# A change to a kernel

A Trainium2 kernel in raw Bass. Each change is traced through the code before it is run; then its result is given, and at the end why.

## The inputs

From the reference program:

~~~python
D_MODEL = 1024
BATCH = 1
SEQ = 512
DEPTH = 4
DEC_BATCH = 8
DEC_SEQ = 1
PAST_LEN = 4096
PAGE_SIZE = 128
N_MIXERS = 3
N_SCONV_LAYERS = (DEPTH + 2) // 3
N_RWKV_LAYERS = (DEPTH + 1) // 3
N_GLA_LAYERS = DEPTH // 3
CONV_W = 3
RMS_EPS = 1e-6
N_MOD = 6
RWKV_HEAD = 64
RWKV_HEADS = D_MODEL // RWKV_HEAD
RWKV_DECAY_LORA = 64
RWKV_A_LORA = 64
RWKV_GATE_LORA = 128
RWKV_GN_EPS = 64e-5
GLA_HEADS = 4
GLA_DK_TOTAL = D_MODEL // 2
GLA_DV_TOTAL = D_MODEL
GLA_DK = GLA_DK_TOTAL // GLA_HEADS
GLA_DV = GLA_DV_TOTAL // GLA_HEADS
GLA_GATE_RANK = 16
GLA_GATE_NORMALIZER = 16.0
GLA_CHUNK = 64
D_FF = ((8 * D_MODEL // 3 + 127) // 128) * 128
kernel_name = 'hybrid_sconv_rwkv7_gla_convffn_adaln_step'
~~~

The reference program's inputs, by name, type and shape:

~~~text
x_prompt: float32 [1, 512, 1024]
x_sample: float32 [8, 1, 1024]
state_conv_a: float32 [2, 8, 2, 1024]
state_shift_b: float32 [1, 8, 1024]
state_wkv_b: float32 [1, 8, 16, 64, 64]
state_gla_c: float32 [1, 8, 4, 128, 256]
state_conv_ffn: float32 [4, 8, 2, 2816]
c_prompt: float32 [1, 1024]
c_sample: float32 [8, 1024]
ada_w: float32 [4, 1024, 6144]
ada_b: float32 [4, 6144]
norm_g: float32 [4, 4, 1024]
sconv_w_in: float32 [2, 1024, 3072]
sconv_conv_w: float32 [2, 3, 1024]
sconv_w_out: float32 [2, 1024, 1024]
rwkv_mu: float32 [1, 6, 1024]
rwkv_w_rkv: float32 [1, 3, 1024, 1024]
rwkv_w0: float32 [1, 1024]
rwkv_w1: float32 [1, 1024, 64]
rwkv_w2: float32 [1, 64, 1024]
rwkv_a0: float32 [1, 1024]
rwkv_a1: float32 [1, 1024, 64]
rwkv_a2: float32 [1, 64, 1024]
rwkv_g1: float32 [1, 1024, 128]
rwkv_g2: float32 [1, 128, 1024]
rwkv_k_k: float32 [1, 1024]
rwkv_k_a: float32 [1, 1024]
rwkv_r_k: float32 [1, 16, 64]
rwkv_lnx_w: float32 [1, 1024]
rwkv_lnx_b: float32 [1, 1024]
rwkv_w_o: float32 [1, 1024, 1024]
gla_w_in: float32 [1, 1024, 3072]
gla_wa1: float32 [1, 1024, 16]
gla_wa2: float32 [1, 16, 512]
gla_ba: float32 [1, 512]
gla_onorm_g: float32 [1, 256]
gla_w_o: float32 [1, 1024, 1024]
ffn_w_up: float32 [4, 1024, 5632]
ffn_conv_w: float32 [4, 3, 2816]
ffn_conv_b: float32 [4, 2816]
ffn_w_down: float32 [4, 2816, 1024]
~~~

## The kernel

This version passes the check below. Parts that the changes do not touch are left out, as marked.

~~~python
import math
from contextlib import ExitStack
import concourse.bass as bass
from concourse import mybir
F32 = mybir.dt.float32
F32R = mybir.dt.float32r
ALU = mybir.AluOpType
ACT = mybir.ActivationFunctionType
AX = mybir.AxisListType
P = 128
D = 1024
TP = 512
NS = 8
T = TP + NS
HALF = T // 2
KT = D // P
# ... lines 17 to 24 left out
HD = 64
NCH = TP // HD
RWKV_GN_EPS = 64e-5
DECAY = -math.exp(-0.5)
LEVELS = (2, 4, 8, 16, 32)
GH = 4
GDV = 256
# ... lines 32 to 44 left out
def ds(i, n):
    return bass.ds(i, n)
def trunk_kernel(nc, A, O, depth):
    ctx = ExitStack()
    with ctx:
        cursor = [(nc.sbuf_base + 63) // 64 * 64]
        def at(name, shape, dt, offset):
            return nc.alloc_sbuf_tensor_at(name, shape, dt, offset=offset)
# ... lines 53 to 60 left out
        u_off = cursor[0]
# ... lines 62 to 67 left out
        w_raw_at = cursor[0]
        w_raw = sb("w_raw", [P, 2, KT, P])
        w_hi_at = cursor[0]
        w_hi = sb("w_hi", [P, 2, KT, P], F32R)
        w_lo = sb("w_lo", [P, 2, KT, P], F32R)
# ... lines 73 to 79 left out
        ident = sb("ident", [P, P])
        ones = sb("ones", [P, QUAD])
        eps_col = sb("eps_col", [P, 1])
        std_at = cursor[0]
# ... lines 84 to 97 left out
        head_ident = sb("head_ident", [P, HD])
        up_masks = sb("up_masks", [P, 1 + len(LEVELS), P])
        eps_gn = sb("eps_gn", [P, 1])
        sum_cols = sb("sum_cols", [P, 3 * QUAD - 1])
        tile_cols, head_cols = sum_cols[:, 0:2 * QUAD - 1], sum_cols[:, QUAD + 1:3 * QUAD - 1]
# ... lines 103 to 109 stand in the diff
        slab_bytes = KT * T * 4
        def slab(name, i, dt=F32):
            return at(name, [P, KT, T], dt, big_off + i * slab_bytes)
        xb_hi, xb_lo = slab("xb_hi", 0, F32R), slab("xb_lo", 1, F32R)
        rw_G, rw_kk, rw_b = slab("rw_G", 0), slab("rw_kk", 1), slab("rw_b", 2)
        rw_u, rw_r, rw_k = slab("rw_u", 2), slab("rw_r", 3), slab("rw_k", 4)
        rw_y, proj_b = rw_kk, rw_G
        gate_off = gate_at
        rw_v = at("rw_v", [P, KT, T], F32, gate_off)
# ... lines 119 to 123 left out
        xf = at("xf", [P, 2, T], F32, std_at)
# ... lines 125 to 127 left out
        lora2 = at("lora2", [HD, 2, D], F32, u_off + slab_bytes)
        gn_tmp = slab("gn_tmp", 0)
# ... lines 130 to 140 stand in the diff
            d = {"ZR": at(f"bd_ZR{q}", [P, 4, P], F32, o)}
            for i, nm in enumerate(("B", "K", "Bh", "Kh", "Em")):
# ... lines 143 to 145 left out
        sc = [at(f"sc{q}", [P, 4, SCW], F32, w_raw_at + q * 5120) for q in range(2)]
        mmt = at("mmt", [P, 4, P], F32, w_raw_at + 10240)
# ... lines 148 to 152 left out
        head_up = at("head_up", [P, 1 + len(LEVELS), HD], F32, std_at + 2048)
# ... lines 154 to 188 left out
        bank = [ctx.enter_context(nc.psum_tensor(f"bank{i}", [P, 512], F32)) for i in range(8)]
        tile_ps = [(bank[0], bank[1]), (bank[2], bank[3])]
# ... lines 191 to 194 left out
        def sem(name):
            return ctx.enter_context(nc.semaphore(name))
        consts_ready = sem("consts_ready")
# ... lines 198 to 204 left out
        lo_done = sem("lo_done")
        block_done = sem("block_done")
# ... lines 207 to 240 left out
        dve_step = sem("dve_step")
# ... lines 242 to 262 left out
        lora_loaded, zw_done, za_done = sem("lora_loaded"), sem("zw_done"), sem("za_done")
        sig_w, sig_a = sem("sig_w"), sem("sig_a")
# ... lines 265 to 273 stand in the diff
        ct_ready, t1_mm, t1_ready, d_mm, mmt_ready = (sem("ct_ready"), sem("t1_mm"), sem("t1_ready"), sem("d_mm"),
                                                      sem("mmt_ready"))
# ... lines 276 to 361 left out
        def _(sp):
            for t in range(4):
                sp.dma_start(x_rows[:, t, :], A["x_prompt"][0, t * P:(t + 1) * P, :]).then_inc(rows_loaded, 16)
            def load_block(n, s, src):
                sp.wait_ge(lo_done, n + 1)
                nk = src.shape[1]
                m = src.shape[2]
                sp.dma_start(w_raw[:, s, 0:nk, 0:m], src).then_inc(w_loaded[s], 16)
            def load_ada(a, s, l, t):
                sp.wait_ge(ada_used, a + 1)
                kh = slice(s * (KT // 2), (s + 1) * (KT // 2))
                src = A["ada_w"][l].rearrange("(k p) c -> p k c", p=P)[:, kh, ds((t - s) * P, 2 * P)]
                sp.dma_start(ada_raw[:, s, :, :], src).then_inc(ada_loaded[s], 16)
            def load_state(q, src):
                sp.wait_ge(st_turned, q + 1)
                sp.dma_start(st_in[0:2 * NS, q_par, :], src).then_inc(st_loaded[q_par], 16)
# ... lines 378 to 384 left out
            for p in plan:
# ... lines 386 to 399 left out
                elif p["kind"] == "rproj":
                    for k, src in enumerate((A["rwkv_w1"][j], A["rwkv_a1"][j], A["rwkv_g1"][j][:, 0:HD],
                                             A["rwkv_g1"][j][:, HD:2 * HD])):
                        if k == 2:
                            sp.wait_ge(block_done, n0 + 2)
# ... lines 405 to 412 left out
                    sp.wait_ge(block_done, n0 + 28 + 2)
# ... lines 414 to 428 left out
                elif p["kind"] == "out":
                    if l % 3 == 1:
                        sp.wait_ge(srow_turned, 8)
# ... lines 432 to 475 left out
        def _(pool):
# ... lines 477 to 504 left out
            for hh in range(2):
# ... lines 506 to 511 left out
                pstep(pool.affine_select(out=head_ident[rs, :], in_=head_ident[rs, :], compare_op=ALU.not_equal, fill=1.0,
                                         base=0, pattern=[[-1, HD]], channel_multiplier=1))
# ... lines 514 to 660 left out
        def _(act):
# ... lines 662 to 724 left out
            for p in plan:
# ... lines 726 to 779 left out
                elif p["kind"] == "rproj":
                    act.wait_ge(shift_turned, 2)
                    act.activation(shift_rows[:, 0:512], bank[6][0:NSEQ, :], ACT.Copy)
                    act.activation(shift_rows[:, 512:D], bank[7][0:NSEQ, :], ACT.Copy).then_inc(urows_copied, 1)
                    act.wait_ge(urows_copied, 1)
                    act.dma_start(O["shift_b_prompt"][0], shift_rows[0:1, :]).then_inc(shift_out, 16)
                    act.dma_start(O["shift_b_sample"][0], shift_rows[1:NSEQ, :]).then_inc(shift_out, 16)
                    def mix_high(o):
                        hi = u_hi if o % 2 == 0 else xb_hi
                        if o == 2:
                            act.wait_ge(block_done, n0 + 1 + 2)
                        elif o == 3:
                            act.wait_ge(block_done, n0 + 2 + 2)
                        elif o >= 4:
                            act.wait_ge(block_done, n0 + 4 + KT * (o - 4) + 2)
                        for k in range(KT):
                            act.wait_ge(mixed, KT * o + k + 1)
                            act.activation(hi[:, k, :], mix_tile(KT * o + k), ACT.Copy).then_inc(xhi_done, 1)
                    def lora_tile(n, s, dst, func):
                        act.wait_ge(block_done, n + 3)
                        act.activation(dst[:, 0:HALF], tile_ps[s][0][0:HD, 0:HALF], func)
                        act.activation(dst[:, HALF:T], tile_ps[s][1][0:HD, 0:HALF], func).then_inc(tile_free[s], 1)
# ... lines 802 to 838 left out
                elif p["kind"] == "gproj":
                    def gate_rank(n, s):
                        act.wait_ge(block_done, n + 3)
# ... lines 842 to 864 left out
                elif p["kind"] == "gla":
                    act.wait_ge(block_done, n0 + 2)
# ... lines 867 to 874 left out
                    act.activation(g_e[:, :, :], g_e[:, :, :], ACT.Exp, scale=-1.0).then_inc(ggate_done, 1)
# ... lines 876 to 878 left out
                    act.activation(g_dec[:, :, :], g_z[:, :, TP:T], ACT.Exp).then_inc(ggate_done, 1)
                    act.wait_ge(gargs_ready, G_SUM)
                    act.activation(g_end[:, :, :], g_G[:, :, GC - 1:TP:GC], ACT.Exp).then_inc(gexp_done, 1)
                    act.activation(g_e[:, :, 0:TP], g_G[:, :, :], ACT.Exp).then_inc(gexp_done, 1)
                    act.wait_ge(gargs_ready, G_TAIL)
                    act.activation(g_z[:, :, 0:TP], g_z[:, :, 0:TP], ACT.Exp).then_inc(gexp_done, 1)
# ... lines 885 to 889 left out
                    for n in range(2 * NGC):
                        act.wait_ge(g_turned, G_K + n + 1)
                        act.activation(g_Vt[:, n // 2, (n % 2) * 512:(n % 2 + 1) * 512], bank[4 + n % 4][:, :],
                                       ACT.Copy).then_inc(g_copied, 1)
# ... lines 894 to 904 left out
                    for lvl in range(len(G_LEVELS)):
                        act.wait_ge(g_pool_done, lvl + 1)
                        z = (g_z2, g_z)[lvl % 2][:, :, 0:TP]
                        act.activation(z, z, ACT.Exp).then_inc(gexp_done, 1)
# ... lines 909 to 922 left out
                    act.dma_start(O["gla_c_prompt"][0, 0].rearrange("h k v -> k h v"), g_S[:, :, :]).then_inc(gS_out, 16)
# ... lines 924 to 931 left out
                    for k in range(KT):
                        act.wait_ge(gon_done, k + 2)
                        act.activation(u_hi[:, k, :], prod[:, k % 2, :], ACT.Copy).then_inc(yhi_done, 1)
                    act.wait_ge(gS_out, 16)
# ... lines 936 to 941 stand in the diff
                            act.wait_ge(done, k + 1)
                            for half in range(2):
# ... lines 944 to 949 stand in the diff
                        act.activation(tmp8[:, k % 2, :], rw_k[:, k, :], ACT.Square, scale=vec("rwkv_k_k", k))\
                           .then_inc(ksq_done, 1)
# ... lines 952 to 992 stand in the diff
                            act.activation(tok[:, :, n * HD:(n + 1) * HD],
                                           bank[bk][:, 0:4 * HD].rearrange("p (i t) -> p i t", i=4), ACT.Copy).then_inc(tok_ready, 1)
                    def scan_step(c, q, one_more, two_more):
                        w = 2 * c + q
                        for lvl in range(len(LEVELS)):
                            for g in range(2):
                                act.wait_ge(t1_mm, 10 * w + 2 * lvl + g + 1)
                                act.activation(t1[:, 2 * g:2 * g + 2, :],
                                               bank[2 * g][:, 0:2 * HD].rearrange("p (i t) -> p i t", i=2),
                                               ACT.Copy).then_inc(t1_ready, 1)
                            if lvl == 0:
                                act.wait_ge(rhs_mm, w + 1)
                                act.activation(rhs_sb[:, :, :], bank[4][:, 0:4 * HD].rearrange("p (i t) -> p i t", i=4),
                                               ACT.Copy).then_inc(rhs_ready, 1)
# ... lines 1007 to 1010 left out
                        act.activation(uu[:, :, :], bank[5][:, 0:4 * HD].rearrange("p (i t) -> p i t", i=4), ACT.Copy)\
                           .then_inc(uu_ready, 1)
                        act.wait_ge(y_mm, w + 1)
                        act.activation(rw_y[:, 4 * q:4 * q + 4, ds(HD * c, HD)],
                                       bank[6][:, 0:4 * HD].rearrange("p (i t) -> p i t", i=4), ACT.Copy)\
                           .then_inc(y_ready, 1)
                        if one_more:
# ... lines 1018 to 1029 stand in the diff
                    act.wait_ge(wkv_copied, 1)
                    for hh in range(2):
                        rs = slice(hh * HD, (hh + 1) * HD)
                        act.dma_start(O["wkv_b_prompt"][0, 0].rearrange("(j a) v k -> a v j k", a=2)[hh],
                                      wkv_out[rs, :, :]).then_inc(wkv_out_done, 16)
                    act.wait_ge(st_updated, 2 * NCH + 2)
                    for k in range(KT):
# ... lines 1037 to 1041 left out
                        act.activation(gn_tmp[:, k % 2, :], rw_y[:, k, :], ACT.Square).then_inc(csq_done, 1)
# ... lines 1043 to 1045 left out
                    for k in range(KT):
                        act.wait_ge(gated, k + 1)
                        act.activation(u_hi[:, k, :], gated_sb[:, k % 2, :], ACT.Copy).then_inc(yhi_done, 1)
# ... lines 1049 to 1066 left out
                elif p["kind"] == "up":
                    act.activation(warm[:, :], eps_col[:, :], ACT.Silu)
                    def hidden_tile(it, e, ahead):
# ... lines 1070 to 1074 left out
                        act.wait_ge(block_done, n + 3)
# ... lines 1076 to 1080 left out
                        act.sem_inc(tile_free[0], 1)
# ... lines 1082 to 1117 left out
            for k in range(5):
                act.wait_ge(y_turned, 2 * k + 1)
                n = P if k < 4 else NS
                act.activation(y_rows[0:n, k, 0:512], bank[(2 * k) % 8][0:n, :], ACT.Copy).then_inc(y_left, 1)
# ... lines 1122 to 1124 left out
        def _(pe):
            all_ones = ones[:, 0:1].to_broadcast([P, P])
            pe.wait_ge(consts_ready, 3)
# ... lines 1128 to 1142 left out
            for s in (block_done, st_turned, tail_turned):
                pe.sem_inc(s, 2)
            pe.sem_inc(ada_used, 2 + GT)
# ... lines 1146 to 1150 left out
            def ada_tile(ah, s, t, first=False):
                pe.wait_ge(ada_loaded[s], 16 * (ah - GT // 2) + 16)
                if s == 0 and not first:
                    fold_pair(ah - GT // 2 - 1, t - 2)
                for k in range(KT // 2):
                    mm = pe.matmul(acc_ps[k * QUAD:(k + 1) * QUAD, 0:2 * P], cT[:, s * (KT // 2) + k, :],
                                   ada_raw[:, s, k, :], start=(s == 0), stop=(s == 1))
# ... lines 1158 to 1175 stand in the diff
                pe.wait_ge(lo_done, n + 4)
                pe.wait_ge(us_ready, pre)
                for k in range(KT):
                    pe.wait_ge(uhi_done, ready[1] + k + 1)
                    for s in range(2):
                        for i, w in enumerate((w_hi, w_lo)):
# ... lines 1182 to 1185 left out
                    for s in range(2):
# ... lines 1187 to 1189 left out
                        if k == KT - 1:
                            mm.then_inc(block_done, 1)
            def turn_state(q, qh, e):
                pe.wait_ge(st_loaded[e], 16 * qh + 16)
                pe.wait_ge(st_placed, q + 1)
                pe.transpose(st_ps[:, 0:P], st_in[:, e, :], ident[:, :]).then_inc(st_turned, 1)
            def turn_tail(q, e):
                pe.wait_ge(tail_copied, q + 3)
                pe.wait_ge(rows_copied, q + 1)
                pe.transpose(tail_ps[0:2 + NS, 0:P], tail[:, e, :], ident[:, :]).then_inc(tail_turned, 1)
# ... lines 1200 to 1259 left out
            for p in plan:
# ... lines 1261 to 1343 left out
                elif p["kind"] == "gla":
# ... lines 1345 to 1410 left out
                    for c in range(NGC):
# ... lines 1412 to 1415 left out
                        for g in range(2):
                            if c >= 2:
                                pe.wait_ge(go_copied, 2 * (c - 2) + g + 1)
                            for i in range(4):
                                hd, half = 2 * g + i // 2, i % 2
                                o = bank[g + 2 * (c % 2)][:, i * P:(i + 1) * P]
                                vs = slice(hd * GDV + half * P, hd * GDV + (half + 1) * P)
# ... lines 1423 to 1437 left out
                            .then_inc(gss_mm, 1)
                    for hd in range(GH):
# ... lines 1440 to 1445 stand in the diff
                            pe.wait_ge(tile_free[slot], t0 // 2 + 1)
                            if k:
                                pe.wait_ge(sig, k)
                            for half in range(2):
                                mm = pe.matmul(tile_ps[slot][half][:, 0:HALF], lora2[:, slot, k * P:(k + 1) * P],
                                               t_lora[:, slot, half * HALF:(half + 1) * HALF], start=True, stop=True)
# ... lines 1452 to 1455 left out
                    pe.wait_ge(sig_a, KT)
                    pe.wait_ge(sig_w, KT)
# ... lines 1458 to 1482 stand in the diff
                            mm = pe.matmul(out(rs), left(rs), right(rs), start=start, stop=stop)
                        return mm
# ... lines 1485 to 1504 left out
                    def scan_step(c, q):
# ... lines 1506 to 1508 left out
                        for lvl in range(len(LEVELS)):
                            for g in range(2):
                                pe.wait_ge(ct_ready, 10 * w + 2 * lvl + g + 1)
                                pe.wait_ge(mmt_ready, 12 * w + 2 * lvl + g + 1)
# ... lines 1513 to 1525 left out
                                mm.then_inc(rhs_mm, 1)
                                pe.wait_ge(tok_ready, 3 * w + 3)
# ... lines 1528 to 1533 stand in the diff
                                    pe.wait_ge(rhs_ready, w + 1)
# ... lines 1535 to 1552 left out
                        for i in range(4):
                            if i % 2 == 0:
                                pe.wait_ge(mmt_ready, 12 * w + 11 + i // 2)
# ... lines 1556 to 1577 left out
                        scores_of_keys(0, 0, i)
                    pe.wait_ge(scores_masked, 4)
# ... lines 1580 to 1594 stand in the diff
                        if k < KT:
                            if k:
                                pe.wait_ge(centred, k)
                            for half in range(2):
                                mm = pe.matmul(tile_ps[0][half][:, 0:HALF], pair_ones[:, :],
                                               rw_y[:, k, half * HALF:(half + 1) * HALF], start=True, stop=True)
# ... lines 1601 to 1625 left out
                elif p["kind"] == "out":
                    xh, xl, ready, r0 = p["x"]
# ... lines 1628 to 1679 left out
        def _(dve):
            step = [0]
            base = [0]
            def link(ins):
                step[0] += 1
                ins.then_inc(dve_step, 1)
                dve.wait_ge(dve_step, base[0] + step[0])
# ... lines 1687 to 1699 left out
            for s in (small_copied, tile_free[0], tile_free[1]):
                dve.sem_inc(s, 1)
            dve.wait_ge(x_copied, X0 + KT)
            for k in range(KT):
                dve.sem_inc(h_ready, 1)
# ... lines 1705 to 1741 left out
            def conv3(q, e, name, row0, m, ft):
# ... lines 1743 to 1746 left out
                dve.scalar_tensor_tensor(conv[:, e, 0:CWD], gate[:, e, 2:2 + CWD], w[2], conv[:, e, 0:CWD],
                                         ALU.mult, ALU.add).then_inc(conv_done, 1)
                dve.wait_ge(conv_done, q + 3)
            def times_tile(e, slot, t_after):
                dve.tensor_tensor(prod[:, e, 0:HALF], conv[:, e, 0:HALF], tile_ps[slot][0][:, 0:HALF], ALU.mult)
                dve.tensor_tensor(prod[:, e, HALF:TP], conv[:, e, HALF:TP], tile_ps[slot][1][:, 0:TP - HALF], ALU.mult)
                dve.tensor_tensor(prod[:, e, TP:T], conv[:, e, TP + 2:CWD:3], tile_ps[slot][1][:, TP - HALF:HALF],
                                  ALU.mult).then_inc(tile_free[slot], 1)
# ... lines 1755 to 1765 left out
            for p in plan:
# ... lines 1767 to 1796 left out
                elif p["kind"] == "post":
# ... lines 1798 to 1803 left out
                    for k in range(KT + 1):
                        if k < KT:
                            step[0] += 1
                            times_rstd(proj_x[:, k, :], proj_x[:, k, :]).then_inc(dve_step, 1)
                        if k:
                            dve.wait_ge(dve_step, base[0] + step[0] - (k < KT))
                            dve.scalar_tensor_tensor(h[:, k - 1, 0:TP], proj_x[:, k - 1, 0:TP],
                                                     mod[:, 2 * KT + k - 1, 0:1], h[:, k - 1, 0:TP], ALU.mult,
                                                     ALU.add).then_inc(h_ready, 1)
                elif p["kind"] == "sconv":
                    j = l // 3
                    b, s, PER = base[0], step[0], 2 * 3
                    with dve.Fori(0, p["iters"]) as it:
                        loop_steps(PER, it)
                        for e in range(2):
                            q, m, n, k = q0 + 2 * it + e, 2 * it + e, n0 + 6 * it + 3 * e, 3 * e
                            dve.wait_ge(tile_free[k % 2], t0 // 2 + 3 * it + k // 2 + 2)
                            dve.wait_ge(block_done, n + 4)
# ... lines 1822 to 1826 left out
                            dve.tensor_tensor(gate[:, e, TP + 4:GW:3], csb[:, e, TP:T],
                                              tile_ps[sl][1][:, TP - HALF:HALF], ALU.mult).then_inc(gate_ready, 1)
                            dve.wait_ge(gate_ready, q + 1)
                            dve.sem_inc(tile_free[sl], 1)
                            conv3(q, e, "sconv_conv_w", j * 3 * KT, m, KT)
                            dve.wait_ge(block_done, n + 5)
# ... lines 1833 to 1837 left out
                elif p["kind"] == "rproj":
# ... lines 1839 to 1847 left out
                    for o, i in enumerate((1, 4, 5, 0, 2, 3)):
                        for k in range(KT):
# ... lines 1850 to 1858 left out
                            dve.scalar_tensor_tensor(mix_tile(m), rw_d[:, k, :], vec("rwkv_mu", i * KT + k),
                                                     rw_u[:, k, :], ALU.mult, ALU.add).then_inc(mixed, 1)
# ... lines 1861 to 1866 left out
                elif p["kind"] == "gla":
# ... lines 1868 to 1896 left out
                    dve.sem_inc(gS_ready, 1)
# ... lines 1898 to 1921 left out
                    def sample(b):
# ... lines 1923 to 1931 left out
                        dve.sem_inc(gvb_used, 1)
# ... lines 1933 to 1955 left out
                    for k in range(KT):
# ... lines 1957 to 1960 left out
                        for cols, r in spread_parts(k // 2 % 2):
                            ins = dve.scalar_tensor_tensor(prod[:, k % 2, cols], g_og[:, k, cols],
                                                           vec("gla_onorm_g", k % 2), r, ALU.mult, ALU.mult)
                        ins.then_inc(gon_done, 1)
# ... lines 1965 to 1970 stand in the diff
                    link(dve.memset(tmp8[:, 5, 0:TP:HD], 0.0))
                    for k in range(KT):
                        dve.wait_ge(sig_w, k + 1)
                        link(dve.tensor_scalar(rw_G[:, k, :], rw_G[:, k, :], DECAY, None, ALU.mult))
                        link(dve.tensor_tensor_scan(tmp8[:, 6 + k % 2, 0:TP], tmp8[:, 5, 0:TP], rw_G[:, k, 0:TP], 0.0,
                                                    ALU.mult, ALU.add))
                        link(dve.tensor_copy(rw_G[:, k, 0:TP], tmp8[:, 6 + k % 2, 0:TP]))
                    dve.sem_inc(prep_done, 1)
# ... lines 1979 to 1981 left out
                    dve.reciprocal(rstd[:, 0:TG], rstd[:, 0:TG]).then_inc(kk_ready, 1)
                    for k in range(KT):
                        dve.wait_ge(ksum_done, KT + k + 1)
                        dve.wait_ge(knorm_done, k + 2)
                        for cols, r in spread_parts(k % 2):
                            ins = dve.scalar_tensor_tensor(rw_kk[:, k, cols], rw_k[:, k, cols], vec("rwkv_k_k", k), r,
                                                           ALU.mult, ALU.mult)
                        link(ins)
                        dve.scalar_tensor_tensor(rw_b[:, k, :], rw_kk[:, k, :], -1.0, rw_b[:, k, :], ALU.mult,
# ... lines 1991 to 2011 stand in the diff
                    dve.sem_inc(st_updated, 2)
                    dve.wait_ge(consts_ready, 4)
                    def build(c, q):
                        b, qs, now = bd[q], slice(4 * q, 4 * q + 4), ds(HD * c, HD)
                        dve.tensor_tensor(b["ZR"][:, :, 0:HD], rw_kk[:, qs, now], b["Ep"][:, :, 0:HD], ALU.mult)
                        dve.tensor_tensor(b["K"][:, :, :], rw_k[:, qs, now], b["Em"][:, :, :], ALU.mult)
# ... lines 2018 to 2031 left out
                    def first_inverse(w, q):
# ... lines 2033 to 2036 left out
                        for g in range(2):
# ... lines 2038 to 2041 left out
                            dve.tensor_tensor(mv, mv, idb, ALU.add).then_inc(mmt_ready, 1)
                    def scan_step(c, q, one_more, two_more):
                        w = 2 * c + q
                        for lvl in range(len(LEVELS)):
                            for g in range(2):
                                gs = slice(2 * g, 2 * g + 2)
                                dve.wait_ge(d_mm, 10 * w + 2 * lvl + g + 1)
                                dve.wait_ge(mmt_ready, 12 * w + 2 * lvl + g + 1)
                                dv = bank[2 * g + 1][:, 0:4 * HD].rearrange("p (i t) -> p i t", i=2)
                                lo = 0 if lvl < len(LEVELS) - 1 else HD
                                dve.tensor_tensor(mmt[:, gs, lo:2 * HD], mmt[:, gs, lo:2 * HD], dv[:, :, lo:2 * HD],
# ... lines 2053 to 2058 stand in the diff
                                    dve.wait_ge(tok_done, 3 * w + 3)
                                    link(build(c + 1, q))
# ... lines 2061 to 2075 left out
                    for q in range(2):
                        dve.wait_ge(exp_done, q + 1)
                        link(build(0, q))
# ... lines 2079 to 2091 stand in the diff
                            scan_step(c, q, True, True)
                        assert step[0] == PER, step[0]
# ... lines 2094 to 2099 stand in the diff
                            for half in range(2):
                                hs = slice(half * HALF, (half + 1) * HALF)
                                ins = dve.scalar_tensor_tensor(rw_y[:, k, hs], tile_ps[0][half][:, 0:HALF], -1.0 / HD,
                                                               rw_y[:, k, hs], ALU.mult, ALU.add)
# ... lines 2104 to 2113 left out
                    for k in range(KT + 2):
# ... lines 2115 to 2120 left out
                        if 1 <= k <= KT:
# ... lines 2122 to 2124 left out
                            dve.scalar_tensor_tensor(rw_y[:, j, :], rw_y[:, j, :], vec("rwkv_lnx_b", j), rw_v[:, j, :],
                                                     ALU.add, ALU.add).then_inc(dve_step, 1)
                        if k >= 2:
                            j = k - 2
                            dve.wait_ge(dve_step, base[0] + step[0] - (k <= KT))
# ... lines 2130 to 2138 left out
                elif p["kind"] == "up":
                    b, s, PER = base[0], step[0], 2 * 3
                    with dve.Fori(0, p["iters"]) as it:
                        loop_steps(PER, it)
                        for e in range(2):
# ... lines 2144 to 2146 left out
                            dve.wait_ge(block_done, n + 4)
# ... lines 2148 to 2152 left out
                elif p["kind"] in ("out", "down"):
                    per = 1 if p["kind"] == "out" else 3
                    b, s, PER = base[0], step[0], 2
# ... lines 2156 to 2168 left out
                    dve.tensor_tensor(csb[:, 0, :], csb[:, 0, :], csb[:, 1, :], ALU.add).then_inc(sum_ready, 1)
# ... lines 2170 to 2192 left out
    arrays, ins, outs = {}, {}, {}
# ... lines 2194 to 2196 left out
        ins[name] = nc.dram_tensor(f"in_{name}_dram", a.shape, F32, kind="ExternalInput").ap()
# ... lines 2198 to 2202 left out
~~~

## The check

Each version is built for the chip and then run in the instruction-level simulator with its race detector on. The run must end, and the outputs must be finite and agree with the reference within bounds. A version can fail by a data race, a semaphore race, a deadlock, NaN or inf, wrong values, a read of memory that it has not written, or a refusal by the build. The simulator fills memory that was never written with NaN and refuses most reads of bytes that still belong to an earlier tile.

## Change 1, to the kernel above

~~~diff
--- before.py
+++ after.py
@@ -103,7 +103,6 @@
         warm = sb("warm", [P, 1])
         prev_at = cursor[0]
         prev_s = sb("prev_s", [P, KT, NS])
-        decay_s = at("decay_s", [P, KT, NS], F32, prev_at)
         one_less_ka = sb("one_less_ka", [P, KT])
         end_decay = sb("end_decay", [P, 2, 4])
         assert cursor[0] <= nc.sbuf_usable_end, cursor[0]
@@ -130,11 +129,12 @@
         gated_sb = at("gated_sb", [P, 2, T], F32, big_off + 4 * T * 4)
         g2 = at("g2", [HD, 2, D], F32, big_off + 2 * slab_bytes)
         tmp8 = at("tmp8", [P, KT, T], F32, u_off)
-        s_tmp = at("s_tmp", [P, HD, HD], F32, u_off)
         s_state = at("s_state", [P, HD, HD], F32, u_off + slab_bytes)
-        SAMPLE_ROWS = ((0, rw_r), (2, rw_v), (5, decay_s), (3, rw_kk), (4, rw_b), (1, rw_k))
-        s_rows = at("s_rows", [NS, 6, D], F32, w_hi_at)
-        s_vec = at("s_vec", [P, 8, HD], F32, std_at)
+        pad = [at(f"pad{i}", [P, KT * (P + 2)], F32, w_raw_at + 19456 + i * 4608) for i in range(2)]
+        s_vec = at("s_vec", [P, 8, HD], F32, w_raw_at + 28672)
+        s_tmp = at("s_tmp", [P, KT, HD], F32, w_raw_at + 30720)
+        SAMPLE_ROWS = ((0, rw_r), (2, rw_v), (5, rw_G), (3, rw_kk), (4, rw_b), (1, rw_k))
+        PAD_BANKS = (7, 7, 7, 6, 6, 6)
         bd = []
         for q in range(2):
             o = u_off + q * 8224
@@ -265,9 +265,9 @@
         ksq_done, ksum_done, knorm_done, kk_ready = (sem("ksq_done"), sem("ksum_done"), sem("knorm_done"),
                                                      sem("kk_ready"))
         prep_done, keys_ready = sem("prep_done"), sem("keys_ready")
-        decay_done, srow_turned, srow_copied = sem("decay_done"), sem("srow_turned"), sem("srow_copied")
-        svec_loaded, sstate_loaded, s_y_done = sem("svec_loaded"), sem("sstate_loaded"), sem("s_y_done")
-        s_state_out, syrow_loaded = sem("s_state_out"), sem("syrow_loaded")
+        pads_zeroed, pad_ready = sem("pads_zeroed"), sem("pad_ready")
+        srow_turned, srow_copied = sem("srow_turned"), sem("srow_copied")
+        sstate_loaded, s_y_done, s_state_out = sem("sstate_loaded"), sem("s_y_done"), sem("s_state_out")
         head_masks, scores_masked = sem("head_masks"), sem("scores_masked")
         exp_done, bd_ready, hat_ready = sem("exp_done"), sem("bd_ready"), sem("hat_ready")
         sc_done, tok_done, tok_ready = sem("sc_done"), sem("tok_done"), sem("tok_ready")
@@ -936,6 +936,22 @@
                     half_of = lambda _n: n0 // 2
                     high(n0, n0 % 2)
                 elif p["kind"] == "rwkv":
+                    def pad_sample(j):
+                        i, src = SAMPLE_ROWS[j]
+                        if j >= 2:
+                            act.wait_ge(srow_turned, j - 1)
+                        for hh in range(2):
+                            rs = slice(hh * HD, (hh + 1) * HD)
+                            ins = act.activation(pad[j % 2].rearrange("p (k c) -> p k c", k=KT)[rs, :, hh:hh + P - 15:16],
+                                                 src[rs, :, TP:T], ACT.Exp if src is rw_G else ACT.Copy)
+                        ins.then_inc(pad_ready, 1)
+                    def sample_rows_out(j):
+                        act.wait_ge(srow_turned, (2, 2, 3, 6, 6, 6)[j])
+                        act.activation(s_vec[:, SAMPLE_ROWS[j][0], :], bank[PAD_BANKS[j]][:, j * HD:(j + 1) * HD], ACT.Copy)\
+                           .then_inc(srow_copied, 1)
+                    act.wait_ge(pads_zeroed, 1)
+                    pad_sample(0)
+                    pad_sample(1)
                     for k in range(KT):
                         for slot, done, dst, bias, sig in ((0, zw_done, rw_G, "rwkv_w0", sig_w),
                                                            (1, za_done, rw_b, "rwkv_a0", sig_a)):
@@ -944,6 +960,10 @@
                                 ins = act.activation(dst[:, k, half * HALF:(half + 1) * HALF],
                                                      tile_ps[slot][half][:, 0:HALF], ACT.Sigmoid, bias=vec(bias, k))
                             ins.then_inc(sig, 1)
+                    act.dma_start(s_state[:, :, :], A["state_wkv_b"][0].rearrange("b h v k -> (b h) v k"))\
+                       .then_inc(sstate_loaded, 16)
+                    for j in range(2):
+                        sample_rows_out(j)
                     for k in range(KT):
                         if k >= 2:
                             act.wait_ge(ksum_done, k - 1)
@@ -952,41 +972,28 @@
                     act.wait_ge(ksum_done, KT)
                     act.activation(std[:, 0:TG], bank[4][:, 0:TG], ACT.Sqrt).then_inc(knorm_done, 1)
                     act.wait_ge(prep_done, 1)
+                    pad_sample(2)
                     for k in range(KT):
                         if k >= 2:
                             act.wait_ge(keys_ready, k - 1)
                         act.activation(tmp8[:, 4 + k % 2, :], rw_b[:, k, :], ACT.Identity,
                                        bias=one_less_ka[:, k:k + 1], scale=vec("rwkv_k_a", k)).then_inc(knorm_done, 1)
-                    act.activation(decay_s[:, :, :], rw_G[:, :, TP:T], ACT.Exp).then_inc(decay_done, 1)
-                    act.wait_ge(kk_ready, KT + 1)
-                    act.wait_ge(keys_ready, KT)
-                    act.dma_start(s_state[:, :, :], A["state_wkv_b"][0].rearrange("b h v k -> (b h) v k"))\
-                       .then_inc(sstate_loaded, 16)
-                    for j, (i, _) in enumerate(SAMPLE_ROWS):
-                        act.wait_ge(srow_turned, j + 1)
-                        act.activation(s_rows[:, i, 0:512], bank[2 * (j % 2)][0:NS, :], ACT.Copy)
-                        act.activation(s_rows[:, i, 512:D], bank[2 * (j % 2) + 1][0:NS, :], ACT.Copy)\
-                           .then_inc(srow_copied, 1)
-                        act.wait_ge(srow_copied, j + 1)
-                        act.dma_start(s_vec[:, i, :], s_rows[:, i, :]).then_inc(svec_loaded, 16)
-                    act.wait_ge(s_y_done, 1)
-                    act.dma_start(O["wkv_b_sample"][0].rearrange("b h v k -> (b h) v k"), s_state[:, :, :])\
-                       .then_inc(s_state_out, 16)
-                    act.dma_start(s_rows[:, 0, :], s_vec[:, 7, :]).then_inc(syrow_loaded, 16)
-                    for hh in range(2):
-                        rs = slice(hh * HD, (hh + 1) * HD)
-                        ins = act.activation(head_up[rs, :, :], up_masks[rs, :, rs], ACT.Copy)
-                    ins.then_inc(head_masks, 1)
+                    sample_rows_out(2)
                     def exponents(c, q):
                         src, b = rw_G[:, 4 * q:4 * q + 4, ds(HD * c, HD)], bd[q]
                         act.activation(b["Ep"][:, :, 1:HD + 1], src, ACT.Exp)
                         act.activation(b["Em"][:, :, :], src, ACT.Exp, scale=-1.0).then_inc(exp_done, 1)
                     for q in range(2):
                         exponents(0, q)
-                    act.wait_ge(srow_turned, 7)
-                    act.activation(rw_y[:, :, TP:T], bank[0][:, 0:KT * NS].rearrange("p (k s) -> p k s", k=KT),
-                                   ACT.Copy).then_inc(srow_copied, 1)
+                    for hh in range(2):
+                        rs = slice(hh * HD, (hh + 1) * HD)
+                        ins = act.activation(head_up[rs, :, :], up_masks[rs, :, rs], ACT.Copy)
+                    ins.then_inc(head_masks, 1)
                     act.sem_inc(y_ready, 1)
+                    act.wait_ge(kk_ready, KT + 1)
+                    act.wait_ge(keys_ready, KT)
+                    for j in range(3, 6):
+                        pad_sample(j)
                     def tokens_out(w):
                         for i, (n, bk) in enumerate(((2, 4), (0, 1), (1, 3))):
                             act.wait_ge(tok_done, 3 * w + i + 1)
@@ -1018,12 +1025,24 @@
                             act.wait_ge(st_mm, w + 1)
                             tokens_out(w + 1)
                     tokens_out(0)
+                    for j in range(3, 6):
+                        sample_rows_out(j)
                     with act.Fori(0, NCH - 1) as c:
                         for q in range(2):
                             scan_step(c, q, True, True)
                     for q in range(2):
                         scan_step(NCH - 1, q, q == 0, False)
                     act.dma_start(g2[:, :, :], A["rwkv_g2"][0].rearrange("(i r) c -> r i c", i=2)).then_inc(g2_loaded, 16)
+                    act.wait_ge(s_y_done, 1)
+                    act.dma_start(O["wkv_b_sample"][0].rearrange("b h v k -> (b h) v k"), s_state[:, :, :])\
+                       .then_inc(s_state_out, 16)
+                    act.wait_ge(srow_turned, 7)
+                    for hh in range(2):
+                        rs = slice(hh * HD, (hh + 1) * HD)
+                        ins = act.activation(rw_y[rs, :, TP:T],
+                                             bank[1][rs, 0:P].rearrange("p (b k a) -> p a k b", b=NS, a=2)[:, hh, :, :],
+                                             ACT.Copy)
+                    ins.then_inc(srow_copied, 1)
                     act.wait_ge(srow_turned, 8)
                     act.activation(wkv_out[:, :, :], bank[0][:, :].rearrange("p (i t) -> p i t", i=KT), ACT.Copy)\
                        .then_inc(wkv_copied, 1)
@@ -1158,18 +1177,21 @@
                 mm.then_inc(ada_used, 1)
             def gemm(n, s, slot, xh, xl, k0, nk, start, stop, ready=None, width=P, mix=0):
                 pe.wait_ge(hi_done, n + 1)
-                pe.wait_ge(lo_done, n + 3)
                 for k in range(nk):
                     if ready is x_ready:
                         pe.wait_ge(x_ready[k % 2], (mix * KT + k) // 2 + 1)
                     elif ready is not None:
                         pe.wait_ge(ready[0], ready[1] + k + 1)
-                    first, final = start and k == 0, stop and k == nk - 1
-                    for i, (w, x) in enumerate(((w_hi, xh), (w_hi, xl), (w_lo, xh))):
+                    for i, x in enumerate((xh, xl)):
                         for half in range(2):
-                            mm = pe.matmul(tile_ps[slot][half][0:width, 0:HALF], w[:, s, k, 0:width],
-                                           x[:, k0 + k, half * HALF:(half + 1) * HALF],
-                                           start=first and i == 0, stop=final and i == 2)
+                            pe.matmul(tile_ps[slot][half][0:width, 0:HALF], w_hi[:, s, k, 0:width],
+                                      x[:, k0 + k, half * HALF:(half + 1) * HALF],
+                                      start=start and k == 0 and i == 0, stop=False)
+                pe.wait_ge(lo_done, n + 3)
+                for k in range(nk):
+                    for half in range(2):
+                        mm = pe.matmul(tile_ps[slot][half][0:width, 0:HALF], w_lo[:, s, k, 0:width],
+                                       xh[:, k0 + k, half * HALF:(half + 1) * HALF], start=False, stop=stop and k == nk - 1)
                 return mm.then_inc(block_done, 1)
             def gemm_pair(n, pre, xh, xl, ready):
                 pe.wait_ge(hi_done, n + 2)
@@ -1440,6 +1462,15 @@
                         pe.wait_ge(gon_done, 1 + 2 * max(hd - 1, 0))
                         spread_rows(hd % 2, hd, 1).then_inc(gss_mm, 1)
                 elif p["kind"] == "rwkv":
+                    def turn_sample(j):
+                        pe.wait_ge(pad_ready, j + 1)
+                        for k in range(KT):
+                            mm = pe.matmul(bank[PAD_BANKS[j]][:, j * HD:(j + 1) * HD], pad[j % 2][:, k * P:(k + 1) * P],
+                                           head_ident[:, :], start=(k == 0), stop=(k == KT - 1))
+                        mm.then_inc(srow_turned, 1)
+                    pe.wait_ge(consts_ready, 4)
+                    turn_sample(0)
+                    turn_sample(1)
                     pe.wait_ge(lora_loaded, 32)
                     for k in range(KT):
                         for slot, done, sig in ((0, zw_done, sig_w), (1, za_done, sig_a)):
@@ -1458,25 +1489,10 @@
                     for k in range(KT):
                         pe.wait_ge(kk_ready, max(k, 1))
                         spread_rows(k % 2, 2 * k, 2).then_inc(ksum_done, 1)
+                    pe.wait_ge(srow_copied, 2)
+                    turn_sample(2)
                     pe.wait_ge(kk_ready, KT + 1)
-                    pe.wait_ge(decay_done, 1)
-                    for j, (i, src) in enumerate(SAMPLE_ROWS):
-                        if j >= 2:
-                            pe.wait_ge(srow_copied, j - 1)
-                        if src is rw_k:
-                            pe.wait_ge(keys_ready, KT)
-                        for k in range(KT):
-                            cols = src[:, k, :] if src is decay_s else src[:, k, TP:T]
-                            mm = pe.transpose(bank[2 * (j % 2) + k // 4][0:NS, (k % 4) * P:(k % 4 + 1) * P], cols,
-                                              ident[:, :])
-                        mm.then_inc(srow_turned, 1)
-                    pe.wait_ge(syrow_loaded, 16)
-                    pe.wait_ge(srow_copied, 6)
-                    for k in range(KT):
-                        mm = pe.transpose(bank[0][:, k * NS:(k + 1) * NS], s_rows[:, 0, k * P:(k + 1) * P],
-                                          ident[0:NS, 0:NS])
-                    mm.then_inc(srow_turned, 1)
-                    pe.wait_ge(srow_copied, 7)
+                    pe.wait_ge(srow_copied, 3)
                     heads = [slice(hh * HD, (hh + 1) * HD) for hh in range(2)]
                     def both(out, left, right, start=True, stop=True):
                         for rs in heads:
@@ -1528,6 +1544,7 @@
                             if one_more and lvl < 4:
                                 if lvl == 1:
                                     pe.wait_ge(y_ready, w + 1)
+                                    pe.wait_ge(srow_copied, 6)
                                 elif lvl == 2:
                                     pe.wait_ge(st_updated, w + 2)
                                 elif lvl == 3:
@@ -1580,15 +1597,23 @@
                     turn_values(0, 0)
                     pe.wait_ge(hat_ready, 1)
                     turn_hats(0)
+                    for j in range(3, 6):
+                        turn_sample(j)
                     for c in range(NCH):
                         for q in range(2):
                             scan_step(c, q)
+                    pe.wait_ge(s_y_done, 1)
+                    pe.wait_ge(mmt_ready, 24 * NCH)
+                    for rs in heads:
+                        mm = pe.matmul(bank[1][rs, 0:P], s_vec[:, 7, :], ident[:, :], start=True, stop=True)
+                    mm.then_inc(srow_turned, 1)
                     pe.wait_ge(st_updated, 2 * NCH + 2)
                     for k in range(KT):
                         mm = both(lambda rs: bank[0][rs, k * HD:(k + 1) * HD], lambda rs: rw_ST[rs, k, :],
                                   lambda rs: ident[rs, rs])
                     mm.then_inc(srow_turned, 1)
                     pe.wait_ge(wkv_copied, 1)
+                    pe.wait_ge(srow_copied, 7)
                     pe.wait_ge(y_ready, 2 * NCH + 1)
                     pe.wait_ge(g2_loaded, 16)
                     for k in range(KT + 1):
@@ -1965,6 +1990,10 @@
                     dve.wait_ge(yhi_done, 2 * KT)
                     link(dve.memset(gate[:, :, 0:2], 0.0))
                 elif p["kind"] == "rwkv":
+                    dve.wait_ge(block_done, n0 + 2)
+                    for i in range(2):
+                        ins = dve.memset(pad[i][:, :], 0.0)
+                    ins.then_inc(pads_zeroed, 1)
                     link(dve.tensor_scalar(one_less_ka[:, :], vecs[:, col["rwkv_k_a"]:col["rwkv_k_a"] + KT], -1.0, 1.0,
                                            ALU.mult, ALU.add))
                     link(dve.memset(tmp8[:, 5, 0:TP], 1.0))
@@ -1991,21 +2020,30 @@
                                                  ALU.mult).then_inc(kk_ready, 1)
                     dve.wait_ge(keys_ready, KT)
                     dve.wait_ge(kk_ready, KT + 1)
-                    dve.wait_ge(svec_loaded, 96)
-                    dve.wait_ge(sstate_loaded, 16)
-                    rows_of = lambda i: s_vec[:, i, :].unsqueeze(1).to_broadcast([P, HD, HD])
-                    cols_of = lambda i: s_vec[:, i, :].unsqueeze(2).to_broadcast([P, HD, HD])
-                    S, W = s_state[:, :, :], s_tmp[:, :, :]
-                    link(dve.tensor_tensor(W, S, rows_of(3), ALU.mult))
-                    link(dve.tensor_reduce(s_vec[:, 6, :], W, AX.X, ALU.add))
-                    link(dve.tensor_tensor(S, S, rows_of(5), ALU.mult))
-                    link(dve.tensor_tensor(W, cols_of(6), rows_of(4), ALU.mult))
-                    link(dve.tensor_tensor(S, S, W, ALU.add))
-                    link(dve.tensor_tensor(W, cols_of(2), rows_of(1), ALU.mult))
-                    link(dve.tensor_tensor(S, S, W, ALU.add))
-                    link(dve.tensor_tensor(W, S, rows_of(0), ALU.mult))
-                    dve.tensor_reduce(s_vec[:, 7, :], W, AX.X, ALU.add).then_inc(s_y_done, 1)
-                    dve.wait_ge(s_y_done, 1)
+                    rows_of = lambda i: s_vec[:, i, :].unsqueeze(1).to_broadcast([P, KT, HD])
+                    cols_of = lambda i, vs: s_vec[:, i, vs].unsqueeze(2).to_broadcast([P, KT, HD])
+                    def sample_state(c, j):
+                        vs, W = ds(KT * c, KT), s_tmp[:, :, :]
+                        S = s_state[:, vs, :]
+                        dve.wait_ge(dve_step, base[0] + step[0])
+                        if j == 0:
+                            ins = dve.tensor_tensor(W, S, rows_of(3), ALU.mult)
+                        elif j == 1:
+                            ins = dve.tensor_reduce(s_vec[:, 6, vs], W, AX.X, ALU.add)
+                        elif j == 2:
+                            ins = dve.tensor_tensor(S, S, rows_of(5), ALU.mult)
+                        elif j == 3:
+                            ins = dve.tensor_tensor(W, cols_of(6, vs), rows_of(4), ALU.mult)
+                        elif j in (4, 6):
+                            ins = dve.tensor_tensor(S, S, W, ALU.add)
+                        elif j == 5:
+                            ins = dve.tensor_tensor(W, cols_of(2, vs), rows_of(1), ALU.mult)
+                        elif j == 7:
+                            ins = dve.tensor_tensor(W, S, rows_of(0), ALU.mult)
+                        else:
+                            ins = dve.tensor_reduce(s_vec[:, 7, vs], W, AX.X, ALU.add)
+                        step[0] += 1
+                        ins.then_inc(dve_step, 1)
                     for q in range(2):
                         link(dve.memset(bd[q]["Ep"][:, :, 0:1], 1.0))
                     link(dve.memset(rw_ST[:, :, :], 0.0))
@@ -2053,6 +2091,8 @@
                                                   ALU.add).then_inc(mmt_ready, 1)
                             if one_more and lvl < 4:
                                 mask_scores(w + 1, 1 - q, lvl)
+                            if 5 * q + lvl < 9:
+                                sample_state(c, 5 * q + lvl)
                             if two_more:
                                 if lvl == 1:
                                     dve.wait_ge(exp_done, w + 3)
@@ -2079,13 +2119,13 @@
                         hat(q, "Bh", "B")
                         hat(q, "Kh", "K").then_inc(hat_ready, 1)
                         receptances(0, q)
-                    dve.wait_ge(block_done, n0 + 2)
-                    dve.wait_ge(srow_turned, 7)
                     dve.wait_ge(head_masks, 1)
                     for i in range(4):
                         mask_scores(0, 0, i)
                     first_inverse(0, 0)
-                    b0, s0, PER = base[0], step[0], 2 * 3
+                    dve.wait_ge(srow_copied, 6)
+                    dve.wait_ge(sstate_loaded, 16)
+                    b0, s0, PER = base[0], step[0], 2 * 3 + 9
                     with dve.Fori(0, NCH - 1) as c:
                         loop_steps(PER, c)
                         for q in range(2):
@@ -2094,6 +2134,8 @@
                     after_loop(b0, s0, PER, NCH - 1)
                     for q in range(2):
                         scan_step(NCH - 1, q, q == 0, False)
+                    dve.wait_ge(dve_step, base[0] + step[0])
+                    dve.sem_inc(s_y_done, 1)
                     for k in range(KT + 1):
                         if k < KT:
                             dve.wait_ge(mean_mm, k + 1)
~~~

### Trace

1. The hunks in order.
 - Tiles: `decay_s` and `s_rows` go. New are `pad[0..1]`, `s_vec` and a smaller `s_tmp`, all offset from `w_raw_at`. `SAMPLE_ROWS` takes `rw_G`; `PAD_BANKS` names banks 7 and 6.
 - Semaphores: `pads_zeroed` and `pad_ready` come; `decay_done`, `svec_loaded` and `syrow_loaded` go.
 - ACT: `pad_sample`, `sample_rows_out`, an earlier `s_state` load, `exponents` and `head_up` ahead of the `kk_ready`/`keys_ready` waits, and the sample output after the scan.
 - PE: `gemm` is split into a w_hi pass and a w_lo pass; `turn_sample`; a final matmul into bank 1.
 - DVE: pad memset, `sample_state` inside `scan_step`, `PER` 15, `s_y_done` by `sem_inc`.

2. Bytes. A pad is 8*130*4 = 4160 in a 4608 pitch: 19456–23616 and 24064–28224. `s_vec` is 28672–30720 and `s_tmp` 30720–32768. The old `s_rows` began at `w_hi_at` (8192) and was 6*1024*4 = 24576 long, so it also ended at 32768. `mmt` ends at 12288; lines 148 to 152, with the other scratch, are left out. The new lifetime is longer. PE's reads of w_lo are over at `dve.wait_ge(block_done, n0 + 2)`, and the "out" loads are held by `sp.wait_ge(srow_turned, 8)`, which still counts 6+1+1. What lies in 24576–32768, and when it is loaded, is in left-out lines.

3. Pad indexing. ACT writes block k at 130k + 16b + hh; `hh:hh + P - 15:16` is 0..112 or 1..113, eight elements. PE's window k starts at 128k, so the column is 16b + 2k + hh, at most 112+14+1 = 127. Does a neighbouring block leak in? Block k-1 ends at 130k-17, below 128k for every k up to 7; block k+1 starts at 130k+130, past 128k+127. Each half of the partitions holds only its own head, and the rest is zero from the memset. With `head_ident` moving, row b*16+2k+hh receives that head's 64 values: the order of `(b h)` in `s_state`. `start=(k == 0)` opens a fresh group each time, and the groups are sequential, so the bank-wide bit clear damages no open sum.

4. Pad reuse. `pad_sample(2)` rewrites pad[0] after `srow_turned` 1; 3 waits 2, 4 waits 3, 5 waits 4. Each is the earlier PE reader of that pad. Closed.

5. Are the pad sources ready? `rw_G` is scaled in all T columns and `prep_done` follows linked operations. `rw_kk`, `rw_b` and `rw_k` come after `kk_ready` KT+1 and `keys_ready` KT. `rw_r` and `rw_v` are read at the start behind only `pads_zeroed`. If DVE evacuates those projections this covers them; if ACT does, its own last `rw_v` write needs an order too, through this wait or another. The deciding lines (802 to 838, 1861 to 1866) are left out.

6. Bank 7 and bank 6. Samples 0 and 1 are read only after `srow_turned` 2, so PE and ACT do not meet in bank 7. Sample 2 waits `srow_copied` 2, and PE waits `srow_copied` 3 before the scan's scores. Samples 3–5 follow `scores_masked` 4, and `sample_rows_out` waits `srow_turned` 6 for all three. In the scan, lvl 1 waits `y_ready` and then `srow_copied` 6, as that level's target is the y bank. The Trainium skill's PSUM page makes two engines in one bank and quadrant an error even at disjoint columns; these waits respect that.

7. Exponents before `keys_ready`: does Ep/Em hit live `tmp8`? Slices are 2080 bytes; the key stage uses 4 and 5, bytes 8320–12480. If the five named tiles follow ZR at 1024 each, with Ep next, bd[0] Em/Ep are about 6144–8208 and bd[1] about 14368–16432. Those touch slices 2, 3, 6 and 7. Slices 6 and 7 were finished by `prep_done`; slices 0 and 1 are clear. Lines 143 to 145, and any Pool use of slices 2 and 3, are left out.

8. `head_up` at `std_at + 2048` is now written before `kk_ready` KT+1. Could `rstd` lie there while PE spreads it? ACT has passed `sample_rows_out(2)`, which waits `srow_turned` 3, and PE issues `turn_sample(2)` after all eight `spread_rows`. The Trainium skill's TensorE page has matmuls complete in program order, so these reads are over.

9. `s_state` shares its address with `lora2`. The DMA is issued after ACT has waited `zw_done` and `za_done` to KT, so PE's lora reads are over. The outgoing DMA is now late; whoever refills that slab must wait `s_state_out`, a semaphore that existed before, whose wait is in left-out lines.

10. `sample_state`. q=0 gives j 0–4 and q=1 gives 5–8: nine steps, and 2*3+9 = 15 agrees with the assert. The loop runs c = 0..6, rows 0–55. Are rows 56–63 missed? The call is outside `one_more` and `two_more`, so `scan_step(NCH - 1, …)` does c=7 also. Every step first waits `base[0] + step[0]`, which covers W, S and `s_vec` row 6, including j=0 overwriting W after the previous trip's j=8. The arithmetic separates by v rows: rows 3, 6, 5, 4, 2/1, 0 keep the old sequence. DVE waits `srow_copied` 6 and `sstate_loaded` 16 before the loop.

11. Deadlock at the start: ACT waits `pads_zeroed`, which needs only old blocks. PE gets `pad_ready` 2 before the lora matmuls, and ACT reads the rows after its sigmoids. `pad_sample(2)` needs `prep_done` and `srow_turned` 1, both reachable. Before the scan, `pad_sample(5)` waits for `turn_sample(3)`, behind `turn_hats(0)`; that needs DVE's hats and masks, for which ACT has already given `exp_done` and `head_masks`. `tokens_out(0)` follows on ACT; the printed tail of PE's preamble waits for no `tok_ready`. DVE waits `srow_copied` 6 only after `first_inverse(0, 0)`. No cycle.

12. Output. `bank[1][rs, 0:P]` gets v by (b,h) from K=128, M=64; every bank 1 read by DVE is over at `mmt_ready` 24*8 = 192, 12 per each of 16 steps. ACT's view `p (b k a) -> p a k b` picks a = hh. PE then waits `srow_copied` 7 = 6+1 before refilling bank 1 and reading `rw_y`. `s_y_done` follows a DVE wait on all steps, so it covers both S and row 7.

13. `gemm`: the first matmul per half starts the group; the w_lo pass adds with start False, and its last matmul signals `block_done`. xh is read again late, but no release occurs inside `gemm`. The same products are summed in a different order. Each half has its own bank. Closed.

14. Operand legality: all PSUM work is on PE, ACT and DVE in F32; the ACT slices start at 0 or 64; the outputs fit one bank. Nothing is refused.

15. Weighing: no printed line gives a certain fault. Left open are the `rw_v` read (step 5), `tmp8` slices 2 and 3, and the late `s_state` output, all resting on left-out lines. The riskiest new access is the early write of `head_up` and Ep/Em, ordered behind PE's spreads by `act.wait_ge(srow_turned, (2, 2, 3, 6, 6, 6)[j])` at j=2. The forecast is a pass, with a data race as the main alternative.

Verdict before the run: it passes the check (chance of passing: 75 in 100).

### Result

The version passed the check.

## Why change 1 passed

A near version failed with a data race:

~~~text
PsumBankConflict: PSUM bank conflict (core 0): Activation READ(bank6) and the earlier PE WRITE(bank6) both use PSUM bank 6, partitions 0-31, and nothing orders them: the earlier instruction is PE instruction #6959 and engine Activation is only synchronized with PE instructions through #6951.
Prior Instruction I-9878 :  PE Matmult out=[dt.float32@bank6_set+256:[[512, 128], [1, 64]]] in=[dt.float32@head_ident_81_set:[[64, 128], [1, 64]], dt.float32@pad0_110_set+896:[[1040, 128], [1, 128]]] start_tensor_calc=False stop_tensor_calc=True tile_size=(128, 128) tile_position=(0, 0)  update:S[srow_turned]++1
[cut]
~~~

From that version to this one:

~~~diff
--- before.py
+++ after.py
@@ -947,5 +947,5 @@
                         ins.then_inc(pad_ready, 1)
                     def sample_rows_out(j):
-                        act.wait_ge(srow_turned, j + 1)
+                        act.wait_ge(srow_turned, (2, 2, 3, 6, 6, 6)[j])
                         act.activation(s_vec[:, SAMPLE_ROWS[j][0], :], bank[PAD_BANKS[j]][:, j * HD:(j + 1) * HD], ACT.Copy)\
                            .then_inc(srow_copied, 1)
@@ -1490,4 +1490,5 @@
                         pe.wait_ge(kk_ready, max(k, 1))
                         spread_rows(k % 2, 2 * k, 2).then_inc(ksum_done, 1)
+                    pe.wait_ge(srow_copied, 2)
                     turn_sample(2)
                     pe.wait_ge(kk_ready, KT + 1)
~~~

The near version broke at a PSUM bank shared by several samples. `PAD_BANKS = (7, 7, 7, 6, 6, 6)` puts samples 3, 4 and 5 in bank 6, at different columns. PE fills them in succession, and ACT copies them out with `sample_rows_out`.

In the near version ACT waited only `j + 1`. The message names the PE write at `bank6_set+256`, which is j = 4 (4 × 64), reading `pad0` at +896, its last block k = 7. That is instruction #6959. ACT was synchronized only through #6951, eight matmuls earlier and therefore likely the last one of sample 3. So the pair is likely ACT's copy of sample 3 against PE still writing sample 4. Disjoint columns do not help: the Trainium skill's PSUM page makes two engines in one bank and quadrant a collision. The message says the same.

The tuple `(2, 2, 3, 6, 6, 6)[j]` holds ACT until all three groups in bank 6 are complete, and both groups of bank 7 at the start. In the other direction, PE's `pe.wait_ge(srow_copied, 2)` precedes sample 2's write to bank 7, and `pe.wait_ge(srow_copied, 6)` precedes the scan's next work at level 1.

On a chip. No chip run of this version is shown, and a pass in the simulator leaves that open.

The trace in hindsight. The forecast was right. Step 6 decided it: it had samples 0 and 1 read only after `srow_turned` 2, samples 3 to 5 only after 6, and cited the collision rule at disjoint columns. Step 15 ranked `head_up` and Ep/Em as riskier, but the near run broke at the bank sharing. Steps 2, 5, 6 (the target bank of level 1), 7, 9 and 11 rested partly on left-out lines. The pass settles, for the simulator only, the `rw_v` read, `tmp8` slices 2 and 3, the late `s_state` output and the unseen scratch: no race or wrong value was reported.

To carry over. When several PE results are packed into one PSUM bank at different columns, check that the copying engine waits for the last PE write to that bank before its first read, and that PE waits for the copies before writing the bank again.
